# A change to a kernel

A Trainium2 kernel in Tile for eight cores. Each change is traced through the code before it is run; then its result is given, and at the end why.

## The inputs

From the reference program:

~~~python
D_MODEL = 1024
BATCH = 1
SEQ = 2048
DEPTH = 1
MIX_WIDTH = D_MODEL
CONV_WIDTH = MIX_WIDTH // 2
SSM_WIDTH = MIX_WIDTH - CONV_WIDTH
CONV_KERNEL = 31
SSM_GROUP = 16
SSM_GROUPS = SSM_WIDTH // SSM_GROUP
SSM_STATE = 64
IN_COLS = 2 * CONV_WIDTH + SSM_WIDTH
FFN_HIDDEN = ((8 * D_MODEL + 3 * 256 - 1) // (3 * 256)) * 256
DT_MIN = 1e-3
DT_MAX = 1e-1
NORM_EPS = 1e-6
kernel_name = "hybrid_conformer_s5_parallel_encoder"
~~~

The reference program's inputs, by name, type and shape, before any split over the cores:

~~~text
x: bfloat16 [1, 2048, 1024]
mix_norm_pre: bfloat16 [1, 1024]
mix_norm_post: bfloat16 [1, 1024]
w_in: bfloat16 [1, 1024, 1536]
conv_dw_w: bfloat16 [1, 31, 512]
conv_dw_b: bfloat16 [1, 512]
conv_ln_g: bfloat16 [1, 512]
conv_ln_b: bfloat16 [1, 512]
ssm_a_re: bfloat16 [1, 2, 32, 64]
ssm_a_im: bfloat16 [1, 2, 32, 64]
ssm_log_dt: bfloat16 [1, 2, 32]
ssm_b_re: bfloat16 [1, 2, 32, 64, 16]
ssm_b_im: bfloat16 [1, 2, 32, 64, 16]
ssm_c_re: bfloat16 [1, 2, 32, 16, 64]
ssm_c_im: bfloat16 [1, 2, 32, 16, 64]
ssm_d: bfloat16 [1, 512]
ssm_glu_w: bfloat16 [1, 512, 512]
ssm_glu_b: bfloat16 [1, 512]
w_out: bfloat16 [1, 1024, 1024]
ffn_norm_pre: bfloat16 [1, 1024]
ffn_norm_post: bfloat16 [1, 1024]
ffn_w_gate: bfloat16 [1, 1024, 2816]
ffn_w_up: bfloat16 [1, 1024, 2816]
ffn_w_down: bfloat16 [1, 2816, 1024]
~~~

## The kernel

This version passes the check below. Parts that the changes do not touch are left out, as marked.

~~~python
import contextlib
import numpy as np
import ml_dtypes
import concourse.bass as bass
import concourse.tile as tile
from concourse import mybir
from concourse.libnrt import PhysicalAddress, get_dma_mask_from_physical, logical_to_physical_core_id
F32 = mybir.dt.float32
BF16 = mybir.dt.bfloat16
ALU = mybir.AluOpType
ACTF = mybir.ActivationFunctionType
NB = 2
T = 8 * NB
NC = 2048 // T
NK = T + 1 + NC
EPS = 1e-6
TWO_PI = 2.0 * np.pi
SIN_SCALE = 6.283185
MAGIC = 1.5 * 2.0 ** 23
def input_shard_spec():
    return {}
def kernel(tc, ins, outs):
    nc = tc.nc
    out = outs[0]
    PE, DVE, ACT, POOL = nc.tensor, nc.vector, nc.scalar, nc.gpsimd
# ... lines 26 to 31 left out
    kk_np = np.tile(np.concatenate([np.arange(T + 1), T * np.arange(NC)]).astype(np.float32)[None], (128, 1))
    consts_np = np.concatenate([ident_np, mask8_np, shift_np, kk_np], axis=1).astype(ml_dtypes.bfloat16)
    NCON = consts_np.shape[1]
    consts_d = nc.inline_tensor(consts_np, name="consts_d")
    sync_dep = mybir.DependencyInfo(mybir.DependencyClass.Sync, mybir.DependencyReason.SCHED_ONLY)
    def after(load, inst):
        tc.add_manual_dep(load.ins, inst.ins.name, sync_dep, reason="keeps the DMA engines free for a send")
    with tc.sbuf_pool(name="sb", bufs=1) as sb, \
# ... lines 40 to 43 left out
        ea = early_stack.enter_context(tc.sbuf_pool(name="ea", bufs=1))
        def bank(dt=F32, cols=512):
            return psp.tile([128, cols], dt, name="ps", tag="ps")
        def slow(eng, out_, in_):
            return eng.dma_start(out=out_, in_=in_, allow_slow_non_contiguous=True)
        def chan_vec(name, n, behind=None):
            t_ = sb.tile([128, n], BF16, name="v_" + name)
            ld = slow(nc.sync, t_[:], ins[name][0].rearrange("(k p) -> p k", p=128))
            if behind is not None:
                after(ld, behind)
            return t_
        def chan_load(name, pat, behind):
            t_ = sb.tile([128, 4], BF16, name="v_" + name)
            after(slow(nc.sync, t_[:], ins[name][0].rearrange(pat, c=4)), behind)
            return t_
        QO, QN = 16, 48
        T0 = ea.tile([16, QN + 15, 8], BF16, name="T0")
        POOL.memset(T0[:], 0.0)
        pid = nc.sync.partition_id()
        mine = bass.ds(pid, 1)
        pid_g = POOL.partition_id()
        mine_g = bass.ds(pid_g, 1)
        consts = sb.tile([128, NCON], BF16, name="consts")
        nc.scalar.dma_start(out=consts[:], in_=consts_d[:])
        ident = consts[:, 0:128]
        mask8 = consts[:, 128:136]
        shift = consts[:, 136:488]
        kk = consts[:, 488:488 + NK]
        def taps_load(j):
            w_ = ins["conv_dw_w"][0].rearrange("k (a s h c) -> s h k a c", a=2, s=8, c=4)[mine]
            slow(nc.sync, T0[8 * j:8 * j + 8, QO - j:QO - j + 31, :].rearrange("h k (a c) -> h k a c", a=2),
                 w_.rearrange("o h k a c -> (o h) k a c"))
        ACT.preload_act_table_set("exp_and_others")
        X = sb.tile([128, 2, 1024], BF16, name="X")
        xv = ins["x"][0].rearrange("(t n r) d -> r n t d", t=2, n=128, r=8)
        for t in range(2):
            nc.sync.dma_start(out=X[:, t, :], in_=xv[mine, :, t, :].rearrange("o n d -> (o n) d"))
            taps_load(t)
        winv = ins["w_in"][0].rearrange("(k p) c -> p k c", p=128)
        win = {}
        def win_load(sec):
            win[sec] = ea.tile([128, 8, 512], BF16, name=f"win{sec}")
            for h in range(2 if sec else 1):
                ks = slice(4 * h, 4 * h + 4) if sec else slice(0, 8)
                nc.sync.dma_start(out=win[sec][:, ks], in_=winv[:, ks, sec:sec + 512])
        win_u = [ea.tile([128, 4, 512], BF16, name=f"win_u{i}") for i in range(2)]
        def win_u_load(i):
            nc.sync.dma_start(out=win_u[i][:], in_=winv[:, 4 * i:4 * i + 4, 1024:1536])
        a_raw = sb.tile([128, 2, 4], BF16, name="a_raw")
        ldt = sb.tile([128, 4], BF16, name="ldt")
        Bt = ea.tile([128, 2, 4, 16], BF16, name="Bt")
        Crow = ea.tile([128, 2, 64], BF16, name="Crow")
        v = ins["ssm_log_dt"][0].rearrange("d (cp c2 s) -> s c2 (d cp)", cp=2, c2=2)
        for c2 in range(2):
            slow(nc.sync, ldt[c2 * 64:(c2 + 1) * 64, :], v[mine, c2].to_broadcast([64, 4]))
        g_pre = chan_vec("mix_norm_pre", 8)
        win_u_load(0)
        win_u_load(1)
        for i, nm in enumerate(("ssm_a_re", "ssm_a_im")):
            v = ins[nm][0].rearrange("d (cp c2 s) p -> s c2 p (d cp)", cp=2, c2=2)
            for c2 in range(2):
                slow(POOL, a_raw[c2 * 64:(c2 + 1) * 64, i, :],
                     v[mine_g, c2].rearrange("o p x -> (o p) x"))
        half_pi = sb.tile([128, 1], F32, name="half_pi")
        POOL.memset(half_pi[:], float(np.pi / 2))
        mhalf = sb.tile([128, 2], F32, name="mhalf")
        POOL.memset(mhalf[:], -0.5)
        ones = sb.tile([128, 128], BF16, name="ones")
        POOL.memset(ones[:], 1.0 / 512)
        for i, nm in enumerate(("ssm_b_re", "ssm_b_im")):
            v = ins[nm][0].rearrange("d (cp c2 s) p h -> s c2 p (d cp) h", cp=2, c2=2)
            for c2 in range(2):
                slow(nc.sync, Bt[c2 * 64:(c2 + 1) * 64, i], v[mine, c2].rearrange("o p x h -> (o p) x h"))
        win_load(512)
        for i, nm in enumerate(("ssm_c_re", "ssm_c_im")):
            v = ins[nm][0].rearrange("d (g s) h p -> s (d g) h p", g=4)
            slow(nc.sync, Crow[:, i, :], v[mine].rearrange("o x h p -> (o x) h p"))
        dv = ins["ssm_d"][0].rearrange("(c s h) -> s h c", c=4, s=8)
        dc0 = sb.tile([16, 4], BF16, name="dc0")
        slow(nc.sync, dc0[:], dv[mine].rearrange("o h c -> (o h) c"))
        win_load(0)
        junk = sb.tile([128, 1024], BF16, name="junk")
        def rstd_of(ss, parts, eps, name):
            r = wk.tile([128, 1], F32, name="rs_" + name)
            m = wk.tile([128, 1], F32, name="rm_" + name)
            if parts == 2:
                DVE.scalar_tensor_tensor(out=m[:], in0=ss[:, 0:1], scalar=eps, in1=ss[:, 1:2],
                                         op0=ALU.add, op1=ALU.add)
            else:
                DVE.tensor_scalar(out=m[:], in0=ss[:, 0:1], scalar1=eps, scalar2=None, op0=ALU.add)
            POOL.tensor_tensor(out=r[:], in0=m[:], in1=mhalf[:, 0:1], op=ALU.pow)
            return r
        def square_sum(src, ss, i, j=0):
            ACT.activation(out=junk[:, j:j + src.shape[-1]], in_=src, func=ACTF.Square, scale=1.0 / 32,
                           accum_out=ss[:, i:i + 1])
        def diagonal(r):
            d = wk.tile([128, 128], BF16, name="dgx")
            DVE.tensor_scalar(out=d[:], in0=ident, scalar1=r[:, 0:1], scalar2=None, op0=ALU.mult)
            return d
        def transposed(xs, d):
            pt = (bank(), bank())
            for k in range(8):
                PE.matmul(pt[k // 4][:, k % 4 * 128:(k % 4 + 1) * 128], lhsT=xs[:, k * 128:(k + 1) * 128], rhs=d[:],
                          start=True, stop=True)
            return pt
        def evacuate_v(pt, dst, t, g):
            DVE.tensor_tensor(out=dst[:, 0:4, t * 128:(t + 1) * 128],
                              in0=pt[0][:, 0:512].rearrange("p (k n) -> p k n", k=4),
                              in1=g[:, 0:4].unsqueeze(2).to_broadcast([128, 4, 128]), op=ALU.mult)
        def evacuate_a(pt, dst, t, gf):
            for k in range(4, 8):
                ACT.activation(out=dst[:, k, t * 128:(t + 1) * 128], in_=pt[1][:, (k - 4) * 128:(k - 3) * 128],
                               func=ACTF.Copy, scale=gf[:, k:k + 1])
        def evacuate(pt, dst, t, g, gf):
            evacuate_v(pt, dst, t, g)
            evacuate_a(pt, dst, t, gf)
        def warm(n):
            wb = bank()
            for _ in range(n):
                PE.matmul(wb[:], lhsT=ident, rhs=consts[:, 0:512], start=True, stop=True)
        tqp = bank()
        warm(2)
        for s in range(8):
            lo, hi = (0, QN) if s == 0 else (max(0, QO - 1 - 2 * s), QO + 31 - 2 * s)
            PE.matmul(tqp[:, 8 * lo:8 * hi], lhsT=shift[0:16, 112 - 16 * s:240 - 16 * s],
                      rhs=T0[:, 2 * s + lo:2 * s + hi, :].rearrange("p q e -> p (q e)"),
                      start=(s == 0), stop=(s == 7), skip_group_check=True)
        Tq = ea.tile([128, QN, 8], BF16, name="Tq")
        gpre_f = sb.tile([128, 8], F32, name="gpre_f")
        hT = ea.tile([128, 8, 256], BF16, name="hT")
        sqs = [sb.tile([128, 2], F32, name=f"sqx{t}") for t in range(2)]
        npar = [0]
        def par(n=4, nm=None):
            npar[0] += 1
            return sb.tile([128, n], F32, name=nm or f"par{npar[0]}")
        def tt(o, a, b, op, eng=DVE):
            eng.tensor_tensor(out=o, in0=a, in1=b, op=op)
        def ts(o, a, s1, s2, o0, o1=None, eng=DVE):
            if o1 is None:
                eng.tensor_scalar(out=o, in0=a, scalar1=s1, scalar2=None, op0=o0)
            else:
                eng.tensor_scalar(out=o, in0=a, scalar1=s1, scalar2=s2, op0=o0, op1=o1)
        are, aim = a_raw[:, 0, :], a_raw[:, 1, :]
        xr, th, trn, rnd, fr, afr, sh, ch, lm, tmp, den = (par() for _ in range(11))
        mag = ea.tile([128, 4, T + 1], F32, name="mag")
        ang = ea.tile([128, 4, NK], F32, name="ang")
        angr = ea.tile([128, 4, NK], F32, name="angr")
        absa = ea.tile([128, 4, NK], F32, name="absa")
        Sn = ea.tile([128, 4, T + 1], F32, name="Sn")
        Cs = ea.tile([128, 4, T + 1], F32, name="Cs")
        Cb = ea.tile([128, 4, NC], BF16, name="Cb")
        S2 = ea.tile([128, 4, 2, NC], BF16, name="S2")
        kb = lambda a, b: kk[:, a:b].unsqueeze(1).to_broadcast([128, 4, b - a])
        pb = lambda v, n: v[:].unsqueeze(2).to_broadcast([128, 4, n])
        K1 = slice(0, T + 1)
        K2 = slice(T + 1, NK)
        dt_ = sb.tile([128, 4], F32, name="dt_")
        rst = []
        junk_v = sb.tile([128, 512], BF16, name="junk_v")
        dgs, pts = [], []
        for t in range(2):
            square_sum(X[:, t, 0:512], sqs[t], 0)
            DVE.scalar_tensor_tensor(out=junk_v[:], in0=X[:, t, 512:1024], scalar=1.0 / 1024, in1=X[:, t, 512:1024],
                                     op0=ALU.mult, op1=ALU.mult, accum_out=sqs[t][:, 1:2])
            rst.append(rstd_of(sqs[t], 2, EPS, "n"))
        ACT.activation(out=dt_[:], in_=ldt[:], func=ACTF.Exp)
        dgs.append(diagonal(rst[0]))
        tt(xr[:], are, dt_[:], ALU.mult)
        tt(trn[:], aim, dt_[:], ALU.mult)
        tt(mag[:], kb(0, T + 1), pb(xr, T + 1), ALU.mult)
        ACT.activation(out=th[:], in_=xr[:], func=ACTF.Tanh, scale=0.5)
        ACT.activation(out=mag[:], in_=mag[:], func=ACTF.Exp)
        ACT.copy(out=Tq[:].rearrange("p q e -> p (q e)"), in_=tqp[:, 0:8 * QN])
        ACT.preload_act_table_set("silu_and_others")
        ts(trn[:], trn[:], float(1.0 / TWO_PI), None, ALU.mult)
        dgs.append(diagonal(rst[1]))
        ts(rnd[:], trn[:], MAGIC, -MAGIC, ALU.add, ALU.add)
        DVE.tensor_copy(out=gpre_f[:], in_=g_pre[:])
        tt(fr[:], trn[:], rnd[:], ALU.subtract)
        tt(tmp[:], aim, aim, ALU.mult)
        tt(ang[:, :, K1], kb(0, T + 1), pb(fr, T + 1), ALU.mult)
        pts = [transposed(X[:, t, :], dgs[t]) for t in range(2)]
        evacuate_v(pts[0], hT, 0, g_pre)
        DVE.scalar_tensor_tensor(out=afr[:], in0=fr[:], scalar=-1.0, in1=fr[:], op0=ALU.mult, op1=ALU.max)
        evacuate_v(pts[1], hT, 1, g_pre)
        ts(angr[:, :, K1], ang[:, :, K1], MAGIC, -MAGIC, ALU.add, ALU.add)
        ts(den[:], th[:], -1.0, 1.0, ALU.mult, ALU.add)
        tt(ang[:, :, K1], ang[:, :, K1], angr[:, :, K1], ALU.subtract)
        DVE.reciprocal(out=den[:], in_=den[:])
        DVE.scalar_tensor_tensor(out=absa[:, :, K1], in0=ang[:, :, K1], scalar=-1.0, in1=ang[:, :, K1],
                                 op0=ALU.mult, op1=ALU.max)
        tt(lm[:], are, are, ALU.mult)
        uT = ea.tile([128, 4, 256], BF16, name="uT")
        cT = ea.tile([128, 4, 256], BF16, name="cT")
        U = ea.tile([128, 4, 256], BF16, name="U")
        Cc = ea.tile([128, 4, 256], BF16, name="Cc")
        ZS = ea.tile([128, 4, 256], BF16, name="ZS")
        CS = ea.tile([128, 4, 256], BF16, name="CS")
        Zr = ea.tile([128, 4, 256], BF16, name="Zr")
        Cr = ea.tile([128, 4, 256], BF16, name="Cr")
        A2A = "R (S h) c n -> S (R h) c n"
        def win_cols(k, sec, ct):
            if sec == 1024:
                return win_u[k // 4][:, k % 4, ct * 128:(ct + 1) * 128]
            return win[sec][:, k, :].rearrange("p (a q c) -> p a c q", a=2, c=4)[:, ct // 4, ct % 4]
        with tc.collective(replica_groups=groups, shared_outs=[U[:], Cc[:], Zr[:], Cr[:]], sems=4) as cc:
            s_u, s_c, s_z, s_k = cc.sems
            def exchange_halves(dst, src, sem):
                inc = 0
                for b in range(2):
                    r_ = slice(b * 64, b * 64 + 64)
                    inc += cc.remote_dma_broadcast_einops(dst[r_], src[r_], remote_sem=sem, rearrange=A2A, sizes={"h": 8})
                cc.wait_inc(sem, inc, acquire=[dst[:]])
                return cc.last_trigger
            def exchange(dst, src, sem):
                inc = cc.remote_dma_broadcast_einops(dst[:], src[:], remote_sem=sem, rearrange=A2A, sizes={"h": 16})
                cc.wait_inc(sem, inc, acquire=[dst[:]])
                return cc.last_trigger
            XS = ea.tile([128, 4, 2, NC + 2], BF16, name="XS")
            POOL.memset(XS[:, :, :, 0:1], 0.0)
            POOL.memset(XS[:, :, :, NC + 1:NC + 2], 0.0)
            CM = ea.tile([128, 8, 3, 16, 8], BF16, name="CM")
            def conv_matrix(e):
                w_ = Tq[:, :, e].rearrange("p (d t) -> p d t", t=16)[:, :, ::-1]
                POOL.tensor_tensor(out=CM[:, e], in0=w_.unsqueeze(3).to_broadcast([128, 3, 16, 8]),
                                   in1=mask8.unsqueeze(1).unsqueeze(1).to_broadcast([128, 3, 16, 8]), op=ALU.mult)
            tt(ang[:, :, K2], kb(T + 1, NK), pb(fr, NC), ALU.mult, POOL)
            ts(angr[:, :, K2], ang[:, :, K2], MAGIC, -MAGIC, ALU.add, ALU.add, POOL)
            ACT.activation(out=sh[:], in_=fr[:], func=ACTF.Sin, scale=SIN_SCALE / 2)
            ACT.activation(out=ch[:], in_=afr[:], func=ACTF.Sin, scale=-SIN_SCALE / 2, bias=half_pi[:])
            evacuate_a(pts[0], hT, 0, gpre_f)
            ACT.activation(out=Sn[:], in_=ang[:, :, K1], func=ACTF.Sin, scale=SIN_SCALE)
            ACT.activation(out=Cs[:], in_=absa[:, :, K1], func=ACTF.Sin, scale=-SIN_SCALE, bias=half_pi[:])
            evacuate_a(pts[1], hT, 1, gpre_f)
            Pr = ea.tile([128, 4, T + 1], F32, name="Pr")
            Pi = ea.tile([128, 4, T + 1], F32, name="Pi")
            E1, q1, q2, w1, w2 = par(), par(), par(), par(8), par(8)
            cq2 = sb.tile([128, 2, 4], F32, name="cq2")
# ... lines 282 to 287 left out
            DVE.reciprocal(out=lm[:], in_=lm[:])
            ts(tmp[:], q1[:], -1.0, 1.0, ALU.mult, ALU.add)
            DVE.scalar_tensor_tensor(out=sm, in0=E1[:], scalar=1.0, in1=q2[:], op0=ALU.add, op1=ALU.mult)
            tt(tmp[:], tmp[:], E1[:], ALU.mult)
# ... lines 292 to 301 left out
            PrE = ea.tile([128, 4, T + 1, 16], BF16, name="PrE")
            PiE = ea.tile([128, 4, T + 1, 16], BF16, name="PiE")
            bq = ea.tile([128, 4, 2, 2, 16], BF16, name="bq")
            bt = [ea.tile([128, 2, 4, 16], F32, name=f"bt{i}") for i in range(2)]
            for i, w_ in enumerate((w1v, w1v[:, ::-1])):
                tt(bt[i][:], Bt[:], w_.unsqueeze(3).to_broadcast([128, 2, 4, 16]), ALU.mult)
            tt(bq[:].rearrange("p x a b h -> p x (a b) h")[:, :, ::3], bt[0][:, 0].unsqueeze(2).to_broadcast([128, 4, 2, 16]),
               bt[0][:, 1].unsqueeze(2).to_broadcast([128, 4, 2, 16]), ALU.subtract)
            tt(bq[:, :, 0, 1], bt[1][:, 0], bt[1][:, 1], ALU.add)
            DVE.scalar_tensor_tensor(out=bq[:, :, 1, 0], in0=bt[1][:, 0], scalar=-1.0, in1=bt[1][:, 1], op0=ALU.mult, op1=ALU.subtract)
            def spread(d, P_, E_, copy):
                copy(out=E_[:, 2 * d:2 * d + 2], in_=P_[:, 2 * d:2 * d + 2].unsqueeze(3).to_broadcast([128, 2, T + 1, 16]))
            S5 = [128, 2, 2, T, 16]
            def product(o_, d, x, E_, q, w_, sel, eng=DVE):
                tt(o_[:, x], E_[:, 2 * d + x, sel].unsqueeze(1).to_broadcast([128, 2, T, 16]),
                   q[:, 2 * d + x, w_].unsqueeze(2).to_broadcast([128, 2, T, 16]), ALU.mult, eng)
            spread(0, Pr, PrE, ACT.copy)
            spread(0, Pi, PiE, ACT.copy)
            tt(ang[:, :, K2], ang[:, :, K2], angr[:, :, K2], ALU.subtract, POOL)
            spread(1, Pi, PiE, POOL.tensor_copy)
            tB1 = ea.tile(S5, BF16, name="tB1")
            product(tB1, 1, 0, PiE, bq, 1, slice(0, T), POOL)
            up_ = [bank() for _ in range(4)]
            def u_part(ct, ks, ts_=slice(0, 256)):
                for k in ks:
                    PE.matmul(up_[ct][:, ts_], lhsT=win_cols(k, 1024, ct), rhs=hT[:, k, ts_],
                              start=(k == 0 and ts_.start == 0), stop=(k == 7), skip_group_check=True)
            for ct in range(4):
                u_part(ct, range(4), slice(0, 128))
            for ct in range(4):
                u_part(ct, range(4), slice(128, 256))
            for ct in range(4):
                u_part(ct, range(4, 8))
            for ct in range(4):
                ACT.copy(out=uT[:, ct, :], in_=up_[ct][:, 0:256])
            t_u = exchange(U, uT, s_u)
            spread(1, Pr, PrE, POOL.tensor_copy)
            product(tB1, 1, 1, PiE, bq, 1, slice(0, T), POOL)
            gluw = ea.tile([128, 4, 512], BF16, name="gluw")
            wout = ea.tile([128, 8, 1024], BF16, name="wout")
            gpost = sb.tile([128, 1024], BF16, name="gpost")
            ld = nc.sync.dma_start(out=gluw[:], in_=ins["ssm_glu_w"][0].rearrange("(c q) j -> q c j", c=4))
            after(ld, t_u)
            ld = nc.sync.dma_start(out=wout[:, 0:4, :], in_=ins["w_out"][0, 0:512].rearrange("(q c) j -> q c j", c=4))
            after(ld, t_u)
            gf_pre = chan_vec("ffn_norm_pre", 8, t_u)
            cln_g, cln_b = chan_load("conv_ln_g", "(q c) -> q c", t_u), chan_load("conv_ln_b", "(q c) -> q c", t_u)
            glu_b = chan_load("ssm_glu_b", "(c q) -> q c", t_u)
            cbias = sb.tile([128, 4], BF16, name="cbias")
            v = ins["conv_dw_b"][0].rearrange("(a s h c) -> s a h c", a=2, s=8, c=4)
            for a in range(2):
                after(slow(nc.sync, cbias[a * 64:a * 64 + 64], v[mine, a].to_broadcast([8, 8, 4])), t_u)
            ld = nc.sync.dma_start(out=wout[:, 4:8, :], in_=ins["w_out"][0, 512:1024].rearrange("(c q) j -> q c j", c=4))
            after(ld, t_u)
            wgv = ins["ffn_w_gate"][0].rearrange("(k p) c -> p k c", p=128)
            wuv = ins["ffn_w_up"][0].rearrange("(k p) c -> p k c", p=128)
            wdv = ins["ffn_w_down"][0].rearrange("(k p) c -> p k c", p=128)
            HC = (5, 5, 6, 6)
            wgc, wuc = [None] * 4, [None] * 4
            def ffn_tiles(i, pool):
                c0, c1 = sum(HC[:i]) * 128, sum(HC[:i + 1]) * 128
                wgc[i] = pool.tile([128, 8, c1 - c0], BF16, name=f"wg{i}", tag=f"wg{i}")
                wuc[i] = pool.tile([128, 8, c1 - c0], BF16, name=f"wu{i}", tag=f"wu{i}")
            def ffn_load(i, which, ks=slice(0, 8), behind=None):
                c0, c1 = sum(HC[:i]) * 128, sum(HC[:i + 1]) * 128
                w_, v_ = (wgc, wgv) if which == 0 else (wuc, wuv)
                ld = nc.sync.dma_start(out=w_[i][:, ks], in_=v_[:, ks, c0:c1])
                if behind is not None:
                    after(ld, behind)
            GT, OT = ([ea.tile([128, 2, 2, T, 16], BF16, name=f"{nm}{d}") for d in range(2)] for nm in ("GT", "OT"))
            def table(dst, d, q, sel, op, eng=DVE, tB=None):
                tA = wk.tile(S5, BF16, name="tA")
                made = tB is not None
                tB = tB if made else wk.tile(S5, BF16, name="tB")
                for x in range(2):
                    product(tA, d, x, PrE, q, 0, sel, eng)
                    if not made:
                        product(tB, d, x, PiE, q, 1, sel, eng)
                tt(dst[d][:], tA[:], tB[:], op, eng)
            rev = slice(T - 1, None, -1)
            rr = ea.tile([128, 2, 2, 2, NC], F32, name="rr")
            G = [ea.tile([128, 2, NB, 128], BF16, name=f"G{x}") for x in range(4)]
            def g_part(x):
                p = bank(BF16, 2 * NB * 128)
                for ri in range(2):
                    for i in range(NB):
                        o = (ri * NB + i) * 128
                        PE.transpose(p[:, o:o + 128], GT[x // 2][:, x % 2, ri, 8 * i:8 * i + 8, :].rearrange("p k h -> p (k h)"), ident)
                ACT.copy(out=G[x][:].rearrange("p a b c -> p (a b c)"), in_=p[:])
            table(GT, 0, bq, rev, ALU.add)
            ACT.activation(out=S2[:, :, 0, :], in_=ang[:, :, K2], func=ACTF.Sin, scale=SIN_SCALE)
            table(GT, 1, bq, slice(0, T), ALU.add, tB=tB1)
            gp = [bank() for _ in range(4)]
            def gate(ct, j, sec, ks=range(8)):
                for k in ks:
                    for a in range(2):
                        o = j * 256 + a * 128
                        for b in range(2):
                            PE.matmul(gp[ct][b * 64:b * 64 + 64, o:o + 128], lhsT=win_cols(k, sec, 4 * a + ct),
                                      rhs=hT[:, k, b::2], start=(k == 0 and a == 0), stop=(k == 7), tile_position=(0, b * 64),
                                      skip_group_check=True)
            tgs = [None] * 4
            def gate_tanh(ct):
                tg = ea.tile([128, 256], F32, name=f"tg{ct}")
                ACT.activation(out=tg[:], in_=gp[ct][:, 0:256], func=ACTF.Tanh, scale=0.5)
                tgs[ct] = tg
            gate(0, 0, 512, range(4))
            gate(1, 0, 512, range(4))
            gate(0, 0, 512, range(4, 8))
            gate(1, 0, 512, range(4, 8))
            ACT.activation(out=absa[:, :, K2], in_=ang[:, :, K2], func=ACTF.Abs)
            ACT.activation(out=Cb[:], in_=absa[:, :, K2], func=ACTF.Sin, scale=-SIN_SCALE, bias=half_pi[:])
            ct_ps = bank(BF16, 256)
            for i in range(2):
                for c2 in range(2):
                    PE.transpose(ct_ps[c2 * 64:(c2 + 1) * 64, i * 128:(i + 1) * 128], Crow[:, i, :], ident,
                                 tile_position=(0, c2 * 64))
            cq = ea.tile([128, 4, 2, 2, 16], BF16, name="cq")
            ctv = ct_ps[:].rearrange("p (i x c h) -> p i x c h", i=2, x=4, c=2)
            for c2 in range(2):
                rows = slice(c2 * 64, (c2 + 1) * 64)
                ACT.copy(out=cq[rows, :, :, 0], in_=ctv[rows, :, :, c2].rearrange("p i x h -> p x i h"))
            ts(cq[:, :, 0, 1], cq[:, :, 1, 0], -1.0, None, ALU.mult, eng=POOL)
            POOL.tensor_copy(out=cq[:, :, 1, 1], in_=cq[:, :, 0, 0])
            Dd = ea.tile([16, 4, 16], BF16, name="Dd")
            POOL.tensor_tensor(out=Dd[:], in0=ident[0:16, 0:16].unsqueeze(1).to_broadcast([16, 4, 16]),
                               in1=dc0[:].unsqueeze(2).to_broadcast([16, 4, 16]), op=ALU.mult)
            g_part(0)
            g_part(1)
            gate(2, 0, 512, range(6))
            g_part(2)
            g_part(3)
            gate(2, 0, 512, range(6, 8))
            table(OT, 0, cq, slice(1, T + 1), ALU.subtract)
            ts(S2[:, :, 1, :], S2[:, :, 0, :], -1.0, None, ALU.mult)
            for cp in range(2):
                POOL.tensor_copy(out=rr[:, cp].rearrange("p d r m -> p d (r m)"),
                                 in_=mag[:, cp::2, T:T + 1].to_broadcast([128, 2, 2 * NC]))
            POOL.memset(rr[:, :, :, :, 0:1], 0.0)
            table(OT, 1, cq, slice(T, 0, -1), ALU.subtract, POOL)
            for ct in range(4):
                for a in range(2):
                    conv_matrix(4 * a + ct)
            Uv = U[:].rearrange("p c (m i) -> p c i m", i=NB)
            Vs = ea.tile([128, 2, 2, 2, NC], BF16, name="Vs")
            for cp in range(2):
                vb = bank()
                for d in range(2):
                    x = 2 * d + cp
                    for ri in range(2):
                        for c2 in range(2):
                            ct = 2 * cp + c2
# ... lines 454 to 458 left out
                for d in range(2):
                    vv = vb[:, 2 * d * NC:(2 * d + 2) * NC].rearrange("p (r m) -> p r m", r=2)
                    ACT.copy(out=Vs[:, cp, d], in_=vv if d == 0 else vv[:, :, ::-1])
            Vm = ea.tile([128, 2, 2, 2, NC], BF16, name="Vm")
            Vt = ea.tile([128, 2, 2, 2, NC], BF16, name="Vt")
            zz = ea.tile([128, 2, 2, 2, NC], BF16, name="zz")
            fl = lambda v_: v_.rearrange("p x r m -> p (x r m)")
            gate_tanh(0)
            gate_tanh(1)
            coef = [(Cb[:, cp::2].unsqueeze(2).to_broadcast([128, 2, 2, NC]), S2[:, cp::2]) for cp in range(2)]
            def demodulate(cp):
                tt(Vm[:, cp], Vs[:, cp], coef[cp][0], ALU.mult)
                tt(Vt[:, cp], Vs[:, cp, :, ::-1, :], coef[cp][1], ALU.mult)
                tt(Vm[:, cp], Vm[:, cp], Vt[:, cp], ALU.add)
            def scan(cp):
                DVE.tensor_tensor_scan(out=fl(zz[:, cp]), data0=fl(rr[:, cp]), data1=fl(Vm[:, cp]), initial=0.0,
                                       op0=ALU.mult, op1=ALU.add)
            def modulate(cp):
                tt(Vm[:, cp], zz[:, cp], coef[cp][0], ALU.mult)
                tt(Vt[:, cp], zz[:, cp, :, ::-1, :], coef[cp][1], ALU.mult)
                tt(XS[:, cp, :, 1:NC + 1], Vm[:, cp, 0], Vt[:, cp, 0], ALU.subtract)
                tt(XS[:, 2 + cp, :, NC:0:-1], Vm[:, cp, 1], Vt[:, cp, 1], ALU.subtract)
            lngf = sb.tile([128, 2, 4], F32, name="lngf")
            POOL.tensor_copy(out=lngf[:, 0], in_=cln_g[:])
            POOL.tensor_copy(out=lngf[:, 1], in_=cln_b[:])
            gbh = sb.tile([128, 4], F32, name="gbh")
            ts(gbh[:], glu_b[:], 0.5, None, ALU.mult, eng=POOL)
            gfpre_f = sb.tile([128, 8], F32, name="gfpre_f")
            POOL.tensor_copy(out=gfpre_f[:], in_=gf_pre[:])
            def value(ct):
                gate(ct, 1, 0)
            def gated(ct):
                DVE.scalar_tensor_tensor(out=cT[:, ct, :], in0=tgs[ct][:], scalar=1.0, in1=gp[ct][:, 256:512],
                                         op0=ALU.add, op1=ALU.mult)
            w = (NB - 1) * 128
            def m_part(cp):
                mp = [bank(), bank()]
                for d in range(2):
                    x = 2 * d + cp
                    gblk = slice(T - 8, T) if d == 0 else slice(0, 8)
                    oblk = slice(0, T - 8) if d == 0 else slice(8, T)
                    for ri in range(2):
                        for c2 in range(2):
# ... lines 502 to 504 left out
                for c2 in range(2):
                    ct = 2 * cp + c2
                    ACT.copy(out=M[:, ct, NB:, :].rearrange("p j c -> p (j c)"), in_=mp[c2][:, 0:w])
                    ACT.copy(out=M[:, ct, 0:NB - 1, :].rearrange("p j c -> p (j c)"), in_=mp[c2][:, w:2 * w])
            klp = [bank(), bank()]
            for c2 in range(2):
                PE.matmul(klp[c2][:, 0:32], lhsT=shift[0:16, 0:128], rhs=Dd[:, c2::2, :], start=True, stop=False, skip_group_check=True)
            for d in range(2):
                for ct in range(4):
                    x, c2 = 2 * d + ct // 2, ct % 2
                    pr = slice(c2 * 64, c2 * 64 + 64)
                    blk = slice(T - 8, T) if d == 0 else slice(0, 8)
                    o = x * 16
                    for ri in range(2):
                        PE.matmul(klp[c2][:, o:o + 16], lhsT=GT[d][pr, x % 2, ri, blk, :].rearrange("p k h -> p (k h)"),
                                  rhs=cq[pr, x, 0, ri, :], start=(ri == 0 and d == 1), stop=(ri == 1), skip_group_check=True)
            gate(3, 0, 512)
            value(0)
            KL = ea.tile([128, 2, 64], BF16, name="KL")
            klv = KL[:].rearrange("p d (cp c2 h) -> p c2 d cp h", cp=2, c2=2)
            for c2 in range(2):
                ACT.copy(out=klv[:, c2], in_=klp[c2][:, 0:64].rearrange("p (d cp h) -> p d cp h", d=2, cp=2))
            gate_tanh(2)
            gate_tanh(3)
            ACT.preload_act_table_set("gelu_apprx_tanh_and_others")
            value(1)
            value(2)
            m0p = bank()
            for t in range(8):
                o = slice(t * 64, t * 64 + 64)
                f0 = 112 + 16 * (7 - t)
                b0 = 112 - 16 * t
                PE.matmul(m0p[:, o], lhsT=shift[:, f0:f0 + 128], rhs=KL[:, 0, :], start=True, stop=False)
                PE.matmul(m0p[:, o], lhsT=shift[:, b0:b0 + 128], rhs=KL[:, 1, :], start=False, stop=True)
            M = ea.tile([128, 4, 2 * NB - 1, 128], BF16, name="M")
            ACT.copy(out=M[:, :, NB - 1, :].rearrange("p c (t h) -> p t c h", t=8),
                     in_=m0p[:].rearrange("p (t c h) -> p t c h", t=8, c=4))
            demodulate(0)
# ... lines 543 to 557 left out
            modulate(1)
            yp = [bank() for _ in range(4)]
            yv = [p[:, 0:256].rearrange("p (m i) -> p i m", i=NB) for p in yp]
            for ct in range(4):
                order = [0] + [j for j in range(-(NB - 1), NB) if j != 0]
                for j in order:
                    i0, i1 = max(0, -j), NB - max(0, j)
                    for i in range(i0, i1):
                        PE.matmul(yv[ct][:, i + j, :], lhsT=M[:, ct, j + NB - 1, :], rhs=Uv[:, ct, i, :],
                                  start=(j == 0 and i == 0), stop=False, skip_group_check=True)
            for cp in range(2):
                for d in range(2):
                    x = 2 * d + cp
                    off = 0 if d == 0 else 2
                    for ri in range(2):
                        for i in range(NB):
                            last = d == 1 and ri == 1 and i == NB - 1
                            for c2 in range(2):
                                pr = slice(c2 * 64, c2 * 64 + 64)
                                PE.matmul(yv[2 * cp + c2][:, i, :],
                                          lhsT=OT[d][pr, cp, ri, 8 * i:8 * i + 8, :].rearrange("p k h -> p (k h)"),
                                          rhs=XS[pr, x, ri, off:off + NC], start=False, stop=last, skip_group_check=True)
                for c2 in range(2):
                    ct = 2 * cp + c2
                    ACT.activation(out=ZS[:, ct, :], in_=yp[ct][:, 0:256], func=ACTF.Gelu_apprx_tanh)
            t_z = exchange(Zr, ZS, s_z)
            for ct in range(4):
                p = bank()
                for b in range(2):
                    for n_, d in enumerate((0, -1, 1)):
                        lo, hi = max(0, -d), 128 - max(0, d)
                        for a in range(2):
                            PE.matmul(p[a * 64:a * 64 + 64, b * 128 + lo:b * 128 + hi],
                                      lhsT=CM[:, 4 * a + ct, d + 1, 8 * b:8 * b + 8, :].rearrange("p t h -> p (t h)"),
                                      rhs=Cc[:, ct, a * 128 + lo + d:a * 128 + hi + d], start=(n_ == 0), stop=(n_ == 2),
                                      tile_position=(0, a * 64), skip_group_check=True)
                ACT.activation(out=CS[:, ct, :].rearrange("p (m b) -> p b m", b=2),
                               in_=p[:, 0:256].rearrange("p (b m) -> p b m", b=2), func=ACTF.Identity, scale=0.5, bias=cbias[:, ct:ct + 1])
            t_k = exchange_halves(Cr, CS, s_k)
            ffn_load(0, 0, behind=t_k)
            ld = nc.sync.dma_start(out=gpost[:], in_=ins["mix_norm_post"][0:1, :].to_broadcast([128, 1024]))
            after(ld, t_k)
            ffn_load(0, 1, slice(4, 8), t_k)
            ffn_load(0, 1, slice(0, 4), t_k)
            gfpp = {}
            for n in (64, 32):
                q = 128 // n
                gfpp[n] = sb.tile([128, 1024 // q], BF16, name=f"gfpp{n}")
# ... lines 606 to 611 left out
            xc = ea.tile([128, 4, 256], BF16, name="xc", tag="uT")
            sq = ea.tile([128, 4, 256], BF16, name="sq", tag="cT")
            Zh = ea.tile([128, 4, 256], BF16, name="Zh", tag="Vt")
            ts(Zh[:], Zr[:], 0.5, None, ALU.mult)
            mixs = ea.tile([128, 4, 256], BF16, name="mixs", tag="Cc")
            mixc = ea.tile([128, 4, 256], BF16, name="mixc", tag="U")
            def glu(jt):
                p = bank()
                for ct in range(4):
                    PE.matmul(p[:, 0:256], lhsT=gluw[:, ct, jt * 128:(jt + 1) * 128],
                              rhs=Zr[:, ct, :], start=(ct == 0), stop=(ct == 3))
                gth = ea.tile([128, 256], BF16, name=f"gth{jt}", tag=f"tg{jt}")
                ACT.activation(out=gth[:], in_=p[:, 0:256], func=ACTF.Tanh, scale=0.5, bias=gbh[:, jt:jt + 1])
                return gth
            def glu_mul(jt, gth):
                DVE.scalar_tensor_tensor(out=mixs[:, jt, :], in0=gth[:], scalar=1.0, in1=Zh[:, jt, :],
                                         op0=ALU.add, op1=ALU.mult)
            mo = [[bank() for _ in range(2)] for _ in range(2)]
            def wout_part(t, k0, k1, hfs=range(2)):
                for hf, k in [(hf, k) for hf in hfs for k in range(k0, k1)]:
                    mx = mixs if k < 4 else mixc
                    PE.matmul(mo[t][hf][:], lhsT=mx[:, k % 4, t * 128:(t + 1) * 128],
                              rhs=wout[:, (k + 4) % 8, hf * 512:(hf + 1) * 512], start=(k == 0), stop=(k == 7))
            mups, vaps, lrps, vrs = ([None] * 2 for _ in range(4))
            tok = [slice(0, 128), slice(128, 256)]
            def mean(t):
                mups[t] = bank()
                for ct in range(4):
                    PE.matmul(mups[t][:, 0:128], lhsT=ones[:], rhs=Cr[:, ct, tok[t]], start=(ct == 0), stop=(ct == 3))
            def centre(t):
                mu = wk.tile([128, 128], BF16, name="mu")
                DVE.tensor_copy(out=mu[:], in_=mups[t][:, 0:128])
                tt(xc[:, :, tok[t]], Cr[:, :, tok[t]], mu[:].unsqueeze(1).to_broadcast([128, 4, 128]), ALU.subtract)
            def squares(t):
                tt(sq[:, :, tok[t]], xc[:, :, tok[t]], xc[:, :, tok[t]], ALU.mult)
            def variance(t):
                vaps[t] = bank()
                for ct in range(4):
                    PE.matmul(vaps[t][:, 0:1], lhsT=sq[:, ct, tok[t]], rhs=ones[:, 0:1], start=(ct == 0), stop=(ct == 3))
                va = wk.tile([128, 1], F32, name="va")
                vrs[t] = wk.tile([128, 1], BF16, name="vr")
                ts(va[:], vaps[t][:, 0:1], EPS, None, ALU.add)
                POOL.tensor_tensor(out=vrs[t][:], in0=va[:], in1=mhalf[:, 0:1], op=ALU.pow)
# ... lines 655 to 668 left out
            def columns_x():
                pt = bank()
                for k in range(4, 8):
                    PE.matmul(pt[:, (k - 4) * 128:(k - 3) * 128], lhsT=X[:, 0, k * 128:(k + 1) * 128],
                              rhs=ident, start=(k == 4), stop=False, skip_group_check=True)
                return pt
            def columns_m(pt):
                d = diagonal(r1[0])
                for k in range(4, 8):
                    PE.matmul(pt[:, (k - 4) * 128:(k - 3) * 128], lhsT=gpb[0][:, k * 128:(k + 1) * 128],
                              rhs=d[:], start=False, stop=(k == 7), skip_group_check=True)
            def half_residual(t, hf):
                DVE.scalar_tensor_tensor(out=X1[:, t, HS[hf]], in0=gpb[t][:, HS[hf]], scalar=r1[t][:, 0:1],
                                         in1=X[:, t, HS[hf]], op0=ALU.mult, op1=ALU.add)
            def columns(t, ks):
                pt = bank(BF16, 1024)
                for k in ks:
                    PE.transpose(pt[:, k % 4 * 128:(k % 4 + 1) * 128], X1[:, t, k * 128:(k + 1) * 128], ident)
                return pt
            def gained(t):
                for hf in range(2):
                    square_sum(mo[t][hf][:], sums[t][0], hf, hf * 512)
                DVE.tensor_tensor(out=gpb[t][:, HS[0]], in0=mo[t][0][:], in1=gpost[:, HS[0]], op=ALU.mult)
                r1[t] = rstd_of(sums[t][0], 2, EPS, "p")
                DVE.tensor_tensor(out=gpb[t][:, HS[1]], in0=mo[t][1][:], in1=gpost[:, HS[1]], op=ALU.mult)
# ... lines 694 to 718 left out
            HS = [slice(0, 512), slice(512, 1024)]
            sums = [[wk.tile([128, 2], F32, name=nm) for nm in ("pss", "ssn")] for t in range(2)]
            X1 = sb.tile([128, 2, 1024], BF16, name="X1")
            gpb = [sb.tile([128, 1024], BF16, name=f"gpb{t}") for t in range(2)]
# ... lines 723 to 734 left out
        wd = la.tile([128, 22, 1024], BF16, name="wd")
        for i in range(2):
            nc.sync.dma_start(out=wd[:, i * 11:(i + 1) * 11, :], in_=wdv[:, i * 11:(i + 1) * 11, :])
        NS = 5
        hid = la.tile([128, 22, 256], BF16, name="hid")
        hps = {}
        def up_gate(ht, ns):
            p = hps.setdefault(ht, None) or bank()
            hps[ht] = p
            ci = next(i for i in range(4) if ht < sum(HC[:i + 1]))
            ho = ht - sum(HC[:ci])
            for j, w_ in enumerate((wgc[ci], wuc[ci])):
                for k in range(8):
                    PE.matmul(p[:, j * 256 + ns.start:j * 256 + ns.stop], lhsT=w_[:, k, ho * 128:(ho + 1) * 128],
                              rhs=h2T[:, k, ns], start=(k == 0), stop=(k == 7))
        def hidden(ht):
            p = hps[ht]
            sg = wk.tile([128, 256], F32, name="sg")
            DVE.tensor_tensor(out=sg[:], in0=p[:, 0:256], in1=R2[:], op=ALU.mult)
            ACT.activation(out=sg[:], in_=sg[:], func=ACTF.Silu)
            DVE.tensor_tensor(out=hid[:, ht, :], in0=sg[:], in1=p[:, 256:512], op=ALU.mult)
        h2T = la.tile([128, 8, 256], BF16, name="h2T")
        def residual_squares(t):
            for hf in range(2):
                square_sum(X1[:, t, HS[hf]], sums[t][1], hf, hf * 512)
# ... lines 760 to 766 left out
        def up_gate_k(ht, k):
            for jj, w_ in enumerate((wgc[0], wuc[0])):
                PE.matmul(hps[ht][:, jj * 256:jj * 256 + 128], lhsT=w_[:, k, ht * 128:(ht + 1) * 128],
                          rhs=h2T[:, k, 0:128], start=(k == 4 and jj == 0), stop=(k == 3), skip_group_check=True)
# ... lines 771 to 783 left out
        ones_1 = la.tile([128, 128], BF16, name="ones_1")
        POOL.memset(ones_1[:], 1.0)
        R2 = la.tile([128, 256], F32, name="R2")
        dg = [[la.tile([128, 128], BF16, name=f"dg{t}{i}") for i in range(2)] for t in range(2)]
        r2c = la.tile([128, 2], F32, name="r2c")
# ... lines 789 to 794 left out
        def row_scales():
            rb = bank()
            for t in range(2):
                for i in range(2):
                    PE.matmul(rb[:, t * 128:(t + 1) * 128], lhsT=ones_1[:], rhs=dg[t][i][:], start=(i == 0), stop=(i == 1))
            ACT.copy(out=R2[:], in_=rb[:, 0:256])
# ... lines 801 to 809 left out
        eps_t = sb.tile([128, 1], F32, name="eps_t")
        POOL.memset(eps_t[:], EPS)
        pairs = {}
        for n in (64, 32):
            q = 128 // n
            pairs[n] = sb.tile([128, 128], BF16, name=f"pairs{n}")
# ... lines 816 to 820 left out
        pairs_f = sb.tile([128, 128], F32, name="pairs_f")
        POOL.tensor_copy(out=pairs_f[:], in_=pairs[32][:])
        pieces = [(0, 64), (64, 64), (128, 64), (192, 32), (224, 32)]
        NP = len(pieces)
        X1p = [la.tile([128, 8 * n], BF16, name=f"X1p{b}") for b, (_, n) in enumerate(pieces)]
        r2p = la.tile([128, NP], F32, name="r2p")
# ... lines 827 to 832 left out
        r2q = la.tile([128, NP], F32, name="r2q")
        POOL.tensor_tensor(out=r2q[:], in0=r2p[:], in1=r2p[:], op=ALU.mult)
        finp = [la.tile([128, 8 * n], BF16, name=f"finp{b}") for b, (_, n) in enumerate(pieces)]
        everyp = [sb.tile([128, 8, 8 * n] if b + 1 < NP else [128, 2, 1024], BF16, name=f"everyp{b}", tag=("wg0", "wu0", "wg1", "wu1", "everyp4")[b])
                  for b, (_, n) in enumerate(pieces)]
        with tc.collective(replica_groups=groups, shared_outs=[e_[:] for e_ in everyp], sems=2 * NP) as cc:
            def to_root(dst, src, sems, rows=None):
                for arm in tc.SwitchCoreId([mybir.EngineType.Pool], n=128):
                    rank = arm.logical % 8
# ... lines 842 to 853 left out
                    if rank == 0:
                        for i in range(2):
                            cc.wait_inc(sems[i], len(moves) * sum(m_.bit_count() for m_ in masks[4 * i:4 * i + 4]),
                                        acquire=[dst[:, 4 * i:4 * i + 4, :] if rows is None else dst[:, i, :]])
            def down(b, ks):
                t0, n = pieces[b]
                for k in ks:
                    for c in range(128 // n):
                        PE.matmul(fps[b][c * n:(c + 1) * n, 0:8 * n], lhsT=hid[:, k, t0:t0 + n],
                                  rhs=wd[:, k, c * 8 * n:(c + 1) * 8 * n], start=(k == 0), stop=(k == 21),
                                  tile_position=(0, c * n))
# ... lines 865 to 883 left out
            for b, (t0, n) in enumerate(pieces):
                fp = fps[b][:, 0:8 * n]
                ssp = wk.tile([128, 1], F32, name="ssp")
                square_sum(fp, ssp, 0)
                halves = [ssp]
                if b + 1 < NP:
                    halves = [wk.tile([128, 1], BF16, name=f"half{i}") for i in range(2)]
# ... lines 891 to 898 left out
                rmp = wk.tile([128, 1], F32, name="rmp")
                rp = wk.tile([128, 1], F32, name="rp")
                ACT.activation(out=rmp[:], in_=sp_[:, 0:1], func=ACTF.Sqrt, scale=r2q[:, b:b + 1], bias=eps_t[:])
                tpp = la.tile([128, 512], F32, name="tpp", bufs=2)
# ... lines 903 to 915 left out
~~~

## The check

Each version is built for the chip and then run in the instruction-level simulator with its race detector on. The run must end, and the outputs must be finite and agree with the reference within bounds. A version can fail by a data race, a semaphore race, a deadlock, NaN or inf, wrong values, a read of memory that it has not written, or a refusal by the build. The simulator fills memory that was never written with NaN and refuses most reads of bytes that still belong to an earlier tile. Tile gives a tile its slot at its first write; tiles of one tag take their slots in the order in which the code first writes them, while other ready work may be reordered; a deadlock over slots is found when the kernel is built.

## Change 1, to the kernel above

~~~diff
--- before.py
+++ after.py
@@ -57,7 +57,7 @@
             after(slow(nc.sync, t_[:], ins[name][0].rearrange(pat, c=4)), behind)
             return t_
         QO, QN = 16, 48
-        T0 = ea.tile([16, QN + 15, 8], BF16, name="T0")
+        T0 = ea.tile([64, QN + 8, 8], BF16, name="T0")
         POOL.memset(T0[:], 0.0)
         pid = nc.sync.partition_id()
         mine = bass.ds(pid, 1)
@@ -78,14 +78,15 @@
         xv = ins["x"][0].rearrange("(t n r) d -> r n t d", t=2, n=128, r=8)
         for t in range(2):
             nc.sync.dma_start(out=X[:, t, :], in_=xv[mine, :, t, :].rearrange("o n d -> (o n) d"))
-            taps_load(t)
         winv = ins["w_in"][0].rearrange("(k p) c -> p k c", p=128)
         win = {}
-        def win_load(sec):
+        def win_load(sec, parts=2):
             win[sec] = ea.tile([128, 8, 512], BF16, name=f"win{sec}")
-            for h in range(2 if sec else 1):
-                ks = slice(4 * h, 4 * h + 4) if sec else slice(0, 8)
-                nc.sync.dma_start(out=win[sec][:, ks], in_=winv[:, ks, sec:sec + 512])
+            for h in range(parts):
+                win_half(sec, h)
+        def win_half(sec, h):
+            ks = slice(4 * h, 4 * h + 4)
+            return nc.sync.dma_start(out=win[sec][:, ks], in_=winv[:, ks, sec:sec + 512])
         win_u = [ea.tile([128, 4, 512], BF16, name=f"win_u{i}") for i in range(2)]
         def win_u_load(i):
             nc.sync.dma_start(out=win_u[i][:], in_=winv[:, 4 * i:4 * i + 4, 1024:1536])
@@ -108,6 +109,8 @@
         POOL.memset(half_pi[:], float(np.pi / 2))
         mhalf = sb.tile([128, 2], F32, name="mhalf")
         POOL.memset(mhalf[:], -0.5)
+        mask8f = sb.tile([128, 8], F32, name="mask8f")
+        POOL.tensor_copy(out=mask8f[:], in_=mask8)
         ones = sb.tile([128, 128], BF16, name="ones")
         POOL.memset(ones[:], 1.0 / 512)
         for i, nm in enumerate(("ssm_b_re", "ssm_b_im")):
@@ -121,7 +124,9 @@
         dv = ins["ssm_d"][0].rearrange("(c s h) -> s h c", c=4, s=8)
         dc0 = sb.tile([16, 4], BF16, name="dc0")
         slow(nc.sync, dc0[:], dv[mine].rearrange("o h c -> (o h) c"))
-        win_load(0)
+        for j in range(8):
+            taps_load(j)
+        win_load(0, 1)
         junk = sb.tile([128, 1024], BF16, name="junk")
         def rstd_of(ss, parts, eps, name):
             r = wk.tile([128, 1], F32, name="rs_" + name)
@@ -161,13 +166,7 @@
             wb = bank()
             for _ in range(n):
                 PE.matmul(wb[:], lhsT=ident, rhs=consts[:, 0:512], start=True, stop=True)
-        tqp = bank()
-        warm(2)
-        for s in range(8):
-            lo, hi = (0, QN) if s == 0 else (max(0, QO - 1 - 2 * s), QO + 31 - 2 * s)
-            PE.matmul(tqp[:, 8 * lo:8 * hi], lhsT=shift[0:16, 112 - 16 * s:240 - 16 * s],
-                      rhs=T0[:, 2 * s + lo:2 * s + hi, :].rearrange("p q e -> p (q e)"),
-                      start=(s == 0), stop=(s == 7), skip_group_check=True)
+        warm(7)
         Tq = ea.tile([128, QN, 8], BF16, name="Tq")
         gpre_f = sb.tile([128, 8], F32, name="gpre_f")
         hT = ea.tile([128, 8, 256], BF16, name="hT")
@@ -213,7 +212,6 @@
         tt(mag[:], kb(0, T + 1), pb(xr, T + 1), ALU.mult)
         ACT.activation(out=th[:], in_=xr[:], func=ACTF.Tanh, scale=0.5)
         ACT.activation(out=mag[:], in_=mag[:], func=ACTF.Exp)
-        ACT.copy(out=Tq[:].rearrange("p q e -> p (q e)"), in_=tqp[:, 0:8 * QN])
         ACT.preload_act_table_set("silu_and_others")
         ts(trn[:], trn[:], float(1.0 / TWO_PI), None, ALU.mult)
         dgs.append(diagonal(rst[1]))
@@ -335,6 +333,7 @@
             for ct in range(4):
                 ACT.copy(out=uT[:, ct, :], in_=up_[ct][:, 0:256])
             t_u = exchange(U, uT, s_u)
+            after(win_half(0, 1), t_u)
             spread(1, Pr, PrE, POOL.tensor_copy)
             product(tB1, 1, 1, PiE, bq, 1, slice(0, T), POOL)
             gluw = ea.tile([128, 4, 512], BF16, name="gluw")
@@ -410,6 +409,7 @@
             gate(0, 0, 512, range(4, 8))
             gate(1, 0, 512, range(4, 8))
             ACT.activation(out=absa[:, :, K2], in_=ang[:, :, K2], func=ACTF.Abs)
+            ACT.activation(out=S2[:, :, 1, :], in_=ang[:, :, K2], func=ACTF.Sin, scale=-SIN_SCALE)
             ACT.activation(out=Cb[:], in_=absa[:, :, K2], func=ACTF.Sin, scale=-SIN_SCALE, bias=half_pi[:])
             ct_ps = bank(BF16, 256)
             for i in range(2):
@@ -433,15 +433,13 @@
             g_part(3)
             gate(2, 0, 512, range(6, 8))
             table(OT, 0, cq, slice(1, T + 1), ALU.subtract)
-            ts(S2[:, :, 1, :], S2[:, :, 0, :], -1.0, None, ALU.mult)
             for cp in range(2):
                 POOL.tensor_copy(out=rr[:, cp].rearrange("p d r m -> p d (r m)"),
                                  in_=mag[:, cp::2, T:T + 1].to_broadcast([128, 2, 2 * NC]))
             POOL.memset(rr[:, :, :, :, 0:1], 0.0)
             table(OT, 1, cq, slice(T, 0, -1), ALU.subtract, POOL)
-            for ct in range(4):
-                for a in range(2):
-                    conv_matrix(4 * a + ct)
+            for e in (0, 4, 1, 2, 3):
+                conv_matrix(e)
             Uv = U[:].rearrange("p c (m i) -> p c i m", i=NB)
             Vs = ea.tile([128, 2, 2, 2, NC], BF16, name="Vs")
             for cp in range(2):
@@ -518,6 +516,12 @@
                     for ri in range(2):
                         PE.matmul(klp[c2][:, o:o + 16], lhsT=GT[d][pr, x % 2, ri, blk, :].rearrange("p k h -> p (k h)"),
                                   rhs=cq[pr, x, 0, ri, :], start=(ri == 0 and d == 1), stop=(ri == 1), skip_group_check=True)
+            tqp = bank()
+            for s2 in range(2):
+                lo, hi = (0, QN) if s2 == 0 else (QO - 15, QO + 23)
+                PE.matmul(tqp[:, 8 * lo:8 * hi], lhsT=shift[0:64, 112 - 64 * s2:240 - 64 * s2],
+                          rhs=T0[:, 8 * s2 + lo:8 * s2 + hi, :].rearrange("p q e -> p (q e)"),
+                          start=(s2 == 0), stop=(s2 == 1), skip_group_check=True)
             gate(3, 0, 512)
             value(0)
             KL = ea.tile([128, 2, 64], BF16, name="KL")
@@ -525,8 +529,12 @@
             for c2 in range(2):
                 ACT.copy(out=klv[:, c2], in_=klp[c2][:, 0:64].rearrange("p (d cp h) -> p d cp h", d=2, cp=2))
             gate_tanh(2)
+            ACT.copy(out=Tq[:].rearrange("p q e -> p (q e)"), in_=tqp[:, 0:8 * QN])
             gate_tanh(3)
             ACT.preload_act_table_set("gelu_apprx_tanh_and_others")
+            for h in range(8):
+                w_ = Tq[:, :, 5:8].rearrange("p (d t) e -> p e d t", t=16)[:, :, :, ::-1]
+                ACT.activation(out=CM[:, 5:8, :, :, h], in_=w_, func=ACTF.Copy, scale=mask8f[:, h:h + 1])
             value(1)
             value(2)
             m0p = bank()
~~~

### Trace

1. The diff, hunk by hunk.
 - T0 goes from [16, 63, 8] to [64, 56, 8] BF16 in `ea`.
 - `taps_load(t)` leaves the X loop. `win_load` gets `parts`, and a new `win_half(sec, h)` loads k slices 0:4 or 4:8.
 - `mask8f` [128, 8] F32 is added in `sb`, filled by POOL.
 - Eight `taps_load(j)` calls follow the `dc0` load, and `win_load(0, 1)` loads only half 0.
 - The early `tqp` bank and its eight matmuls go; `warm(2)` becomes `warm(7)`.
 - The early `ACT.copy` into Tq goes.
 - `after(win_half(0, 1), t_u)` is added behind the U exchange.
 - `S2[:, :, 1, :]` becomes an ACT Sin with negative scale, and the DVE negation goes.
 - The POOL loop over `conv_matrix` covers e = 0, 4, 1, 2, 3 and keeps its place.
 - A new `tqp` bank with two matmuls follows the klp matmuls.
 - The `ACT.copy` into Tq stands between `gate_tanh(2)` and `gate_tanh(3)`, then eight ACT activations fill `CM[:, 5:8]`.

2. T0 bounds. `T0[8*j:8*j+8, QO-j:QO-j+31, :]` gives rows 0:8, columns 16:47 for j=0; rows 24:32, columns 13:44 for j=3; rows 56:64, columns 9:40 for j=7. All lie within 64 rows and 56 columns. The POOL memset covers the whole tile before the DMAs in code order. A partition now holds 896 bytes against 1008, so T0 needs no more room per partition.

3. Do the two new matmuls produce the old Tq? Formerly row 16s+8j+h held tap k at q = 16-j+k-2s, that is, q = 16-J+k with J = 2s+j. Now row 64*s2+8j+h reads T0 column 8*s2+q, so q = 16-j+k-8*s2 = 16-J+k with J = 8*s2+j. The layout agrees. For s2=0 the rhs is columns 0:48; for s2=1, lo=1, hi=39, columns 9:47. J=15 starts at q=1 and J=8 ends at q=38, so the window covers every tap. The shift slices are 112:240 and 48:176, each 128 wide. The old slices moved the output by 16 rows per 16 columns; these move it by 64 per 64. K is 64 for both operands, starting at partition 0. The output is at most 384 fp32 columns, within one 512-column bank. The first matmul has start on all 128 rows and columns 0:384; the second adds on a subset. The accumulation is sound.

4. win[0]. `win_load(0, 1)` writes k 0:4, and `win_half(0, 1)` writes k 4:8 behind `t_u`. The printed reader is `value(ct)` = `gate(ct, 1, 0)`, over k 0..7, traced after both loads. Tile's dependency tracking makes those reads wait for both. `win_load(512)` uses the default of 2 parts, so its halves are unchanged. This closes.

5. S2. `S2[:, :, 1, :]` becomes sin(-2πx) from `ang[:, :, K2]`, the same operand that produced slot 0 with positive scale; sine is odd. `ang` K2 is reduced by the POOL subtraction traced earlier. The readers are `coef`, traced later. `absa` K2 is still written by Abs before the Cb Sin. The value agrees within table error.

6. New ACT operands. `scale=mask8f[:, h:h+1]` is a [128, 1] F32 per-partition SBUF scalar, which the Trainium skill's ScalarE page describes as a legal pointer scale. The input for e=5..7 has shape [128, 3, 3, 16] and so has `CM[:, 5:8, :, :, h]`; three free dimensions. `mask8f` is written by POOL from `consts`, traced before. h runs 0..7 and fills the last axis of 8. These activations follow the Tq copy in code order, so their input is written. No fault there.

7. Does the moved bank create a slot cycle? Around tqp the live banks are gp[0], gp[1], gp[2], two klp and tqp, then gp[3]: seven. The pool's buffer count is not printed. The tqp reader is an ACT copy behind `gate_tanh(2)`, which needs gp[2], whose matmuls were traced earlier. Neither depends on a later bank, so no cycle appears from the printed lines.

8. Who writes Tq before its first read? `conv_matrix(e)` begins with `w_ = Tq[:, :, e].rearrange(...)` and issues a `POOL.tensor_tensor` with that view as `in0`. The calls run at
 `for e in (0, 4, 1, 2, 3): conv_matrix(e)`,
 directly after `table(OT, 1, ..., POOL)`. The only printed write of Tq is now
 `ACT.copy(out=Tq[:]..., in_=tqp[:, 0:8 * QN])`,
 which stands after the Vs part, the klp matmuls, the new tqp matmuls, KL and `gate_tanh(2)`. The former early copy, at the `mag` Exp, is deleted. First trip: e=0 reads Tq columns at element 0 with no earlier write. Middle trip, e=1: the same. Last trip, e=3: the same. Only e=5..7, on ACT, stand behind the copy.

9. Could Tile place the ACT copy ahead of the POOL reads? Dependencies come from access history in code order. The read is recorded first and the copy second, so the copy is a write after a read and must wait for the five POOL instructions. Reordering of ready work therefore cannot bring the copy ahead; the edge fixes the wrong order. Nor is it a race, since the pair is ordered.

10. Could some earlier write cover those bytes? Tq is its own `ea` tile with its own default tag, and nothing else printed is tagged "Tq". Its slot is to come at its first write, which is the late copy. So the five reads touch a tile that has no contents. The left-out lines 282-287 and 292-301 cannot be inspected, but the diff does not touch them, and in the passing code Tq was already filled by the deleted copy. Of CM's eight e planes, 0..4 would then be made from unwritten bytes, and the conv matmuls take all of CM for `4*a + ct` with ct 0..3.

11. Weighing. The T0 re-layout, the split win[0] load, the S2 sine and the ACT half of CM hold. The one fault, certain on every schedule, is the read of Tq by `conv_matrix(0)` ahead of its only write. It is met at that first POOL instruction, before any NaN could travel through CM and the convolution to an output. A refusal while building over a tile with no slot is the alternative shape; the plain form is a read of never-written memory. The forecast is a failure by that read.

Verdict before the run: it reads memory that it has not written, or goes out of bounds (chance of passing: 4 in 100).

### Result

The version read memory that it had not written, or went out of bounds.

~~~text
concourse.bass_interp.WorkerFailure: Worker process crashed during simulation: 2 (exit code 1), 4 (exit code 1), 5 (exit code 1), 7 (exit code 1), 8 (exit code 1)
Worker 2 raised RuntimeError: Attempt to read data for sbuf tensor Tq_174 (id: 24) accessed memory that's uninitialized
(The other workers' errors are in this exception's `raised`, and on stderr.)
~~~

## Trying a fix

Step 8 found it: `Tq_174`, id 24 in the message, is the Tq that `conv_matrix(0)` reads before its only write; 2 is a worker. The five calls need that write first in code order, so the loop moves behind it and the merged matmuls stay put.

~~~diff
--- before.py
+++ after.py
@@ -439,6 +439,4 @@
             POOL.memset(rr[:, :, :, :, 0:1], 0.0)
             table(OT, 1, cq, slice(T, 0, -1), ALU.subtract, POOL)
-            for e in (0, 4, 1, 2, 3):
-                conv_matrix(e)
             Uv = U[:].rearrange("p c (m i) -> p c i m", i=NB)
             Vs = ea.tile([128, 2, 2, 2, NC], BF16, name="Vs")
@@ -531,4 +529,6 @@
             gate_tanh(2)
             ACT.copy(out=Tq[:].rearrange("p q e -> p (q e)"), in_=tqp[:, 0:8 * QN])
+            for e in (0, 4, 1, 2, 3):
+                conv_matrix(e)
             gate_tanh(3)
             ACT.preload_act_table_set("gelu_apprx_tanh_and_others")
~~~

The copy fills all 384 elements of Tq, and every POOL or ACT reader now follows it. The POOL calls write planes 0 to 4 and ACT writes 5 to 7, ahead of the convolution. No tile or bank is added. The copy needs nothing from a later POOL instruction, so no printed cycle appears. The main risk is a fault that the crash hid, in the seven live banks, the ACT planes or the left-out lines. Chance of passing: 88 in 100.

The patched version passed the check.

The run confirms that the read of unwritten `Tq` is gone and that no other fault shows in this check; the patched version was not run on a chip. The patch cures the fault and keeps the change whole. Moving the two `tqp` matmuls and the copy ahead of the old loop is another place to mend; that was not run.

## Why change 1 failed

The rule, from Tile's model: dependencies follow the order in which the code issues accesses, so a read issued ahead of a tile's write is never made to wait for it. Before the change, the early copy stood ahead of these reads and protected them.

A chip would be harmed: planes 0 to 4 of `CM` would be built from whatever bytes lay there, and the convolution uses them. That follows from the code; not run.

The trace in hindsight. The forecast was right. Steps 8 and 9 decided it, and both hold. Step 7 rested on an unprinted pool size, and step 10 on left-out lines 282-287 and 292-301. The run settles step 11's alternative of a build refusal: the build went through and the simulator objected. The patched version differs from change 1 only in the place of the loop. Its pass shows, in the simulator, no second fault in the T0 layout, the split `win[0]` load, the negative-scale Sin or the moved `tqp` bank, though no run tested any of them alone.

To carry over. When a change moves the only write of a tile later, list every read of that tile, including those inside helpers such as `conv_matrix` whose call site stays put, and check that each is issued after the write.
